# A change to a kernel

A Trainium2 kernel in raw Bass. Each change is traced through the code before it is run; then its result is given, and at the end why.

## The inputs

From the reference program:

~~~python
D_MODEL = 1024
BATCH = 1
SEQ = 256
DEPTH = 1
DEC_BATCH = 8
DEC_SEQ = 1
PAST_LEN = 2048
PAGE_SIZE = 128
N_MEM = 256
CHUNK = 128
A_GROUPS = 4
A_GROUP_DIM = 128
A_WIDTH = A_GROUPS * A_GROUP_DIM
B_PAIRS = ((128, 1), (512, 4), (2048, 16))
B_HEADS_PER_GROUP = 4
B_HEADS = B_HEADS_PER_GROUP * len(B_PAIRS)
B_HEAD_DIM = 64
B_WIDTH = B_HEADS * B_HEAD_DIM
B_OUT = B_HEADS_PER_GROUP * B_HEAD_DIM
BAND_BLOCK = 128
C_HEADS = 4
C_HEAD_DIM = 128
C_WIDTH = C_HEADS * C_HEAD_DIM
N_BRANCH = 3
REL_BUCKETS = 32
REL_MAX_DIST = 2048
N_EXPERTS = 32
TOP_K = 4
D_FF = D_MODEL
SWIGLU_LIMIT = 7.0
SWIGLU_ALPHA = 1.702
MOE_BLOCK = 128
EPS = 1e-6
NEG_INF = -1e30
IN_SPLITS = (B_WIDTH, 2 * B_WIDTH, 3 * B_WIDTH, 3 * B_WIDTH + A_WIDTH, 3 * B_WIDTH + 2 * A_WIDTH, 3 * B_WIDTH + 2 * A_WIDTH + C_WIDTH)
IN_WIDTH = 3 * B_WIDTH + 2 * A_WIDTH + C_WIDTH + N_BRANCH * D_MODEL
kernel_name = 'hybrid_gmlp_dilated_moe_step'
~~~

The reference program's inputs, by name, type and shape:

~~~text
x_prompt: float32 [1, 256, 1024]
x_sample: float32 [8, 1, 1024]
cache_win0_kv: float32 [1, 8, 128, 2, 4, 64]
cache_win1_kv: float32 [1, 8, 512, 2, 4, 64]
cache_win2_kv: float32 [1, 8, 2048, 2, 4, 64]
cache_mem_kv: float32 [1, 8, 256, 2, 4, 128]
mem_prompt: float32 [1, 256, 1024]
rel_bias: float32 [32, 12]
norm_mix: float32 [1, 1024]
norm_mem: float32 [1, 1024]
w_in: float32 [1, 1024, 6912]
ln_v_g: float32 [1, 512]
ln_v_b: float32 [1, 512]
w_spatial: float32 [1, 4, 128, 128]
b_spatial: float32 [1, 4, 128]
w_mem_kv: float32 [1, 1024, 1024]
w_branch_a: float32 [1, 512, 1024]
w_branch_b: float32 [1, 256, 1024]
w_branch_c: float32 [1, 512, 1024]
w_out: float32 [1, 1024, 1024]
norm_ffn: float32 [1, 1024]
w_router: float32 [1, 1024, 32]
b_router: float32 [1, 32]
w_gate_up: float32 [1, 32, 1024, 2048]
b_gate_up: float32 [1, 32, 2048]
w_down: float32 [1, 32, 1024, 1024]
b_down: float32 [1, 32, 1024]
norm_final: float32 [1024]
~~~

## The kernel

This version passes the check below. Parts that the changes do not touch are left out, as marked.

~~~python
import math
from contextlib import ExitStack
import concourse.bass as bass
import numpy as np
from concourse import mybir
F32 = mybir.dt.float32
F32R = mybir.dt.float32r
BF16 = mybir.dt.bfloat16
I32 = mybir.dt.int32
U32 = mybir.dt.uint32
ALU = mybir.AluOpType
ACT = mybir.ActivationFunctionType
AX = mybir.AxisListType
P = 128
D = 1024
KD = D // P
SEQ = 256
NS = 8
NT = SEQ + NS
TILES = ((0, 128), (128, 128), (256, NS))
PAIRS = ((128, 1), (512, 4), (2048, 16))
NG = len(PAIRS)
HPG = 4
NH = NG * HPG
HD = 64
BW = NH * HD
REL_BUCKETS = 32
REL_MAX_DIST = 2048
AG = 4
NM = 256
CH = 4
CD = 128
E = 32
TOPK = 4
EPS = 1e-6
NEG = -1e30
LIMIT = 7.0
ALPHA = 1.702
C_SCALE = 1.0 / math.sqrt(CD)
B_SCALE = 1.0 / math.sqrt(HD)
SLOTS = 64
PASSES = -(-NT // SLOTS)
CHUNKS = KD + KD // 2
RAW = 8
HALVES = 2 * KD
SPLIT = 4
PARTS = 3
HANK = 384
QO, KO, VO, UO, ZO, CO, GO = 0, BW, 2 * BW, 3 * BW, 3 * BW + 512, 3 * BW + 1024, 3 * BW + 1536
def t5_bucket(dist):
    dist = np.maximum(np.asarray(dist), 0)
    exact = REL_BUCKETS // 2
    ratio = np.log(np.maximum(dist, exact) / exact) / math.log(REL_MAX_DIST / exact)
    large = np.minimum(exact + (ratio * (REL_BUCKETS - exact)).astype(np.int32), REL_BUCKETS - 1)
    return np.where(dist < exact, dist, large).astype(np.int32)
# ... lines 56 to 76 left out
    def cols(w, a, b):
        return w[0, :, a:b].rearrange("(k p) c -> p k c", p=P)
    def whole(w, p):
        return w[0].rearrange("(k p) c -> p k c", p=p)
# ... lines 81 to 126 left out
ROTATING = {"vec", "wsp", "rel", "sbias", "memT", "kc", "xT", "vc", "kct", "q", "k", "v", "kt", "qc", "qs", "qcs", "vts",
            "selfb", "sk", "skc", "zv", "zu", "vat", "sp", "p", "g", "ssum", "sv", "wo", "hT", "rt", "pos"}
LAST_USE = {("kc", 3): 0, ("vc", 1): 1, ("q", 3): 2, ("k", 1): 3, ("k", 5): 4, ("v", 2, 0): 5, ("v", 2, 1): 6, ("qc", 3): 7,
# ... lines 130 to 136 left out
def here(nc):
    return nc.sbuf_base
def build(nc, I, C, O):
# ... lines 140 to 145 left out
    with ExitStack() as ctx:
        def sb(name, shape, dt=F32):
            return ctx.enter_context(nc.sbuf_tensor(name, shape, dt))
        def sem(name):
            return ctx.enter_context(nc.semaphore(name))
        scratch = sb("scratch", [P, 4 * 2048])
        split = nc.alloc_sbuf_tensor_at("split", [P, SPLIT, 2, D], F32R, offset=here(nc) - 4 * 2048 * 4)
        ring = sb("ring", [P, 8 * 2048])
        def block_view(name, p=P):
            n = block_at[name] % 4
            k = blocks[block_at[name]][1].shape[1]
            c = blocks[block_at[name]][1].shape[2]
            return ring[0:p, n * 4096:n * 4096 + k * c].rearrange("p (k c) -> p k c", k=k)
        def chunk_slot(k):
            return 2 + k % 4 if k < KD else (k - 2) % RAW
        def chunk_view(k):
            s = chunk_slot(k)
            return ring[:, s * 2048:(s + 1) * 2048]
        kv_b = [scratch[:, n * 1792:n * 1792 + 768].rearrange("p (g c) -> p g c", g=NG) for n in range(2)]
        kv_c = [scratch[:, n * 1792 + 768:(n + 1) * 1792].rearrange("p (t c) -> p t c", t=2) for n in range(2)]
        probs = [scratch[:, 3584 + n * 768:3584 + (n + 1) * 768] for n in range(2)]
        probs_t = [scratch[:, 5120 + n * 768:5120 + (n + 1) * 768] for n in range(2)]
# ... lines 168 to 171 left out
        merged_at = here(nc)
# ... lines 173 to 182 left out
        kc = sb("kc", [P, CH * NM + 2 * 1024])
# ... lines 184 to 187 left out
        bT_all = sb("bT", [P, HPG * NT])
# ... lines 189 to 192 left out
        ident, triu, before, flip, valid = (sq[:, 0:P], sq[:, P:2 * P], sq[:, 2 * P:3 * P], sq[:, 3 * P:4 * P],
                                            sq[:, 4 * P:4 * P + 3])
# ... lines 195 to 210 left out
        flat = merged[:, :, :].rearrange("p k t -> p (k t)")
# ... lines 212 to 226 left out
        br = sb("br", [P, E])
        flat_qk = qk[:, :, :].rearrange("p a b -> p (a b)")
        xr = flat_qk[:, 0:3 * D].rearrange("p (t c) -> p t c", t=3)
        h_low = flat_qk[0:SLOTS, 0:2 * D]
        gate = flat_qk[0:SLOTS, 2 * D:3 * D]
        xparts = kvt[:].bitcast(BF16).rearrange("p (a t c) -> p a t c", a=PARTS, t=3)
        brow = kc[0:E, 0:3 * D]
        up, sig, y_tok = (kc[0:SLOTS, n * D:(n + 1) * D] for n in range(3))
        bias = va[:, :, :].rearrange("p t c -> p (t c)").bitcast(BF16)
        gfin = qcT[:, :, :].rearrange("p a b -> p (a b)")[:, 0:D]
        gT = bT_all[0:SLOTS, 0:NT]
        sel_g = bT_all[:, 264:456].rearrange("p (t s) -> p t s", t=3)
        sel_p = bT_all[:, 456:552].bitcast(BF16).rearrange("p (t s) -> p t s", t=3)
        sel_b = bT_all[:, 552:616].bitcast(BF16)
        xg = wsp[:, :, :].rearrange("p a b -> p (a b)").rearrange("p (k s) -> p k s", k=KD)
        xsplit = nc.alloc_sbuf_tensor_at("xsplit", [P, KD, 2 * SLOTS], F32R, offset=merged_at)
        actT = flat[:, 1024:1536].rearrange("p (k s) -> p k s", k=KD)
        small = uT[:, :, :].rearrange("p a b -> p (a b)")
        lg = small[:, 0:96].rearrange("p (t e) -> p t e", t=3)
        mx8 = small[:, 96:120].rearrange("p (t e) -> p t e", t=3)
# ... lines 247 to 251 left out
        gw = small[:, 672:768].rearrange("p (t e) -> p t e", t=3)
        posm = small[:, 768:768 + 99].rearrange("p (t e) -> p t e", t=3)
# ... lines 254 to 257 left out
        psum = ctx.enter_context(nc.psum_tensor("psum", [P, 8 * 512], F32))
        bank = [psum[:, n * 512:(n + 1) * 512] for n in range(4)]
        wide = [psum[:, (4 + 2 * n) * 512:(6 + 2 * n) * 512] for n in range(2)]
        p_h, p_y, p_x, p_s = psum[:, 0:4 * 512], wide[0], wide[0][:, 0:512], (wide[1][:, 0:512], wide[1][:, 512:1024])
        rel_rows = nc.dram_tensor("rel_rows", [NG, HPG, HANK], F32)
        s_sq, s_vecr, s_wsp, s_rel, s_sels, s_lnw, s_bsp, s_w00 = (sem("in_" + n) for n in (
            "square", "vectors", "wsp", "rel", "sample", "lnw", "bsp", "w00"))
# ... lines 265 to 267 left out
        s_chunk_in = [sem(f"chunk_in{n}") for n in range(RAW)]
        s_down_used = sem("down_used")
# ... lines 270 to 277 left out
        s_kvout, s_kvcout, s_vaout = sem("out_kv"), sem("out_memkv"), sem("out_chunk_v")
# ... lines 279 to 282 left out
        s_tmax, s_texp = sem("top_shifted"), sem("top_exp")
        s_accout = sem("experts_summed")
        s_dve, s_act = sem("dve_step"), sem("act_step")
        s_p, s_pg, s_selb, s_gath, s_xf, s_xhi, s_xg, s_hi, s_lo, s_split_used, s_low, s_gate, s_sig, s_actv, s_aturn, s_actT, s_ytok, \
            s_gturn, s_gT, s_scat, s_acc, s_loop, s_y, s_upg = (sem("moe_" + n) for n in (
                "select", "gated_select", "bias_select", "gathered", "x_rows", "x_high", "x_split", "high", "low", "split_used",
                "h_low", "gate", "sigmoid", "act", "act_turned", "actT", "y_tok", "g_turned", "gT", "scattered", "added", "dve_step", "y", "up_times_gate"))
        s_bhi, s_bmid, s_bias, s_bres, s_parts, s_pstep = (sem("bias_" + n) for n in ("high", "mid", "done", "rest", "x_parts", "x_step"))
        s_iota = sem("iota")
        s_carry = sem("waits_carried")
        s_finj, s_fin, s_finT = sem("final_turned"), sem("final_rows"), sem("final_added")
        def taken(eng, *s):
            eng.wait_ge(s_taken[job[s] % 3], job[s] // 3 + 1)
        block = ctx.enter_context(nc.Block())
        @block.sync
        def _(sp):
# ... lines 299 to 308 left out
            def shift(g, bs):
                w = PAIRS[g][0]
                src = caches[g][0, bs, 1:w].rearrange("b w a h c -> b (w a h c)")
                dst = O[6 + g][0, bs, 0:w - 1].rearrange("b w a h c -> b (w a h c)")
                sp.dma_start(dst, src).then_inc(s_copy, 16)
# ... lines 314 to 328 left out
            def chunk(e, k):
                s = chunk_slot(k)
                if k < KD:
                    src = I["w_gate_up"][0, e, k * P:(k + 1) * P, :]
                    dst = chunk_view(k)
                else:
                    r = (k - KD) * 2 * P
                    src = I["w_down"][0, e, r:r + 2 * P, :].rearrange("(j p) c -> p j c", p=P)
                    dst = chunk_view(k).rearrange("p (j c) -> p j c", j=2)
                sp.dma_start(dst, src).then_inc(s_chunk_in[s], 16)
            def chunk_dyn(e, k):
                s = chunk_slot(k)
                if k < KD:
                    src = I["w_gate_up"][0, bass.ds(e, 1), k * P:(k + 1) * P, :].rearrange("e p c -> p (e c)")
                    dst = chunk_view(k)
                else:
                    r = (k - KD) * 2 * P
                    src = I["w_down"][0, bass.ds(e, 1), r:r + 2 * P, :].rearrange("e (j p) c -> p (e j) c", p=P)
                    dst = chunk_view(k).rearrange("p (j c) -> p j c", j=2)
                sp.dma_start(dst, src).then_inc(s_chunk_in[s], 16)
            ORDER = (0, 1, 2, 3, 4, 5, 8, 9, 10, 11, 6, 7)
            for k in ORDER:
                if k < KD and k >= 4:
                    sp.wait_ge(s_lo, 2 * (k - 3))
                else:
                    sp.wait_ge(s_job, last_job[{2: 17, 4: 18, 6: 19, 0: 20}[chunk_slot(k) // 2 * 2]])
                chunk(0, k)
            def one_expert(n32, e):
                for k in ORDER:
                    if k >= KD:
                        sp.wait_ge(s_down_used, n32 * 4 + (k - KD + 1 - 4))
                    elif k >= 4:
                        sp.wait_ge(s_lo, n32 * HALVES + 2 * (k - 3))
                    else:
                        sp.wait_ge(s_lo, n32 * HALVES + (2 * (k + 5) - HALVES))
                    chunk_dyn(e, k)
            with sp.Fori(1, E) as e:
                one_expert(e, e)
            sp.wait_ge(s_done["posm"], 1)
            flag = sp.value_load(over[0:1, 0:1], min_val=0, max_val=NT)
            with sp.If(flag > SLOTS):
# ... lines 370 to 390 left out
            def stream(n):
                b, a = n % NS, n // NS
                if n >= 2:
                    pool.wait_ge(s_kv_used, n - 1)
                for g, (w, dil) in enumerate(PAIRS):
                    src = caches[g][0, b, :, a].rearrange("(j r) h c -> j r (h c)", r=dil)[:, 0, :]
                    pool.dma_start(kv_b[n % 2][:, g, :], src).then_inc(s_kvin[n % 2], 16)
                src = I["cache_mem_kv"][0, b, :, a].rearrange("(t p) h c -> p t (h c)", p=P)
                pool.dma_start(kv_c[n % 2], src).then_inc(s_kvin[n % 2], 16)
# ... lines 400 to 425 left out
        def _(pe):
            def mm(out, lhsT, rhs, start=True, stop=True, **kw):
                return nc.tensor.matmul(out, lhsT, rhs, start=start, stop=stop, **kw)
            def turn(out, in_, n):
                return nc.tensor.transpose(out, in_, ident[0:n, 0:n])
            landed = set()
            def weights(name):
                n = block_at[name]
                if name not in landed:
                    pe.wait_ge(s_block_in[n % 4], 16 * (n // 4 + 1))
                    landed.add(name)
                return block_view(name, blocks[n][1].shape[0])
            def wide_tile(out, w, m, rhs, kn=KD):
                for k in range(kn):
                    last = mm(out, w[:, k, m * P:(m + 1) * P], rhs[:, k, :], k == 0, k == kn - 1)
                return last
            def row_tile(out, lhs, w, t, n):
                t0, tn = TILES[t]
                for k in range(KD):
                    last = mm(out[0:tn, 0:n], lhs[:, k, t0:t0 + tn], w[:, k, 0:n], k == 0, k == KD - 1)
                return last
            pe.wait_ge(s_sq, 16)
            pe.wait_ge(s_done["ones"], 2)
            for s in steps:
# ... lines 450 to 624 left out
                elif kind == "hT":
                    k, = a
                    pe.wait_ge(s_done["xr"], 1)
                    for t, (t0, tn) in enumerate(TILES):
                        last = turn(o[:, t0:t0 + tn], xr[0:tn, t, k * P:(k + 1) * P], tn)
# ... lines 630 to 641 left out
                    last.then_inc(s_job, 1)
            for n in range(len(job) - 3, len(job)):
                pe.wait_ge(s_taken[n % 3], n // 3 + 1)
            def gather(count):
                pe.wait_ge(s_p, count)
                for k in range(KD):
                    for i in range(3 * PARTS):
                        t, tn = i // PARTS, TILES[i // PARTS][1]
                        last = mm(p_x[:, k * SLOTS:(k + 1) * SLOTS], xparts[0:tn, i % PARTS, t, k * P:(k + 1) * P], sel_p[0:tn, t, :],
                                  i == 0, i == 3 * PARTS - 1)
                last.then_inc(s_gath, 1)
            def scatter(n33, c):
                if c >= 2:
                    pe.wait_ge(s_acc, n33 * KD + (c - 1))
                mm(p_s[c % 2][:, 0:NT], y_tok[:, c * P:(c + 1) * P], gT).then_inc(s_scat, 1)
            def one_pass(b):
                gather(b * (E + 1) + 1)
                with pe.Fori(0, E) as i:
                    n33 = b * (E + 1) + i
                    n32 = b * E + i
                    for q in range(HALVES):
                        k, half = q // 2, q % 2
                        ho = p_h[:, half * D:(half + 1) * D]
                        if q == 0:
                            pe.wait_ge(s_xg, n33 + 1)
                        if q == 1:
                            pe.wait_ge(s_ytok, n33 + 1)
                            pe.wait_ge(s_gT, n33 + 1)
                        if 1 <= q <= KD:
                            scatter(n33, q - 1)
                        if q == KD + 4:
                            pe.wait_ge(s_acc, n33 * KD + KD)
                            pe.wait_ge(s_pg, n32 + 1)
                            pe.sem_inc(s_carry, 1)
                            for t, (t0, tn) in enumerate(TILES):
                                last = turn(p_s[1][0:SLOTS, t0:t0 + tn], sel_g[0:tn, t, :], tn)
                            last.then_inc(s_gturn, 1)
                        pe.wait_ge(s_lo, n32 * HALVES + (q + 1))
                        for part in range(2):
                            for n in range(2):
                                cs = slice(n * 512, (n + 1) * 512)
                                last = mm(ho[:, cs], xsplit[:, k, :], split[:, q % SPLIT, part, cs], k == 0 and part == 0,
                                          k == KD - 1 and part == 1, skip_group_check=True)
                        last.then_inc(s_split_used, 1)
                        if q == HALVES // 2:
                            pe.wait_ge(s_selb, n32 + 1)
                            for n in range(4):
                                mm(p_h[:, n * 512:(n + 1) * 512], sel_b[0:PARTS * E, :], bias[0:PARTS * E, n * 512:(n + 1) * 512], False, False,
                                   skip_group_check=True)
                    gather(n33 + 2)
                    pe.wait_ge(s_actv, n32 + 1)
                    pe.sem_inc(s_carry, 1)
                    for k in range(KD):
                        last = turn(p_s[0][:, k * SLOTS:(k + 1) * SLOTS], gate[:, k * P:(k + 1) * P], SLOTS)
                    last.then_inc(s_aturn, 1)
                    pe.wait_ge(s_actT, n32 + 1)
                    pe.wait_ge(s_xf, n33 + 2)
                    for k in range(KD):
                        c = KD + k // 2
                        if k % 2 == 0:
                            pe.wait_ge(s_chunk_in[chunk_slot(c)], n32 * 16 + 16)
                        w = chunk_view(c).rearrange("p (j c) -> p j c", j=2)[:, k % 2, :]
                        for n in range(2):
                            cs = slice(n * 512, (n + 1) * 512)
                            last = mm(p_y[0:SLOTS, cs], actT[:, k, :], w[:, cs], k == 0, k == KD - 1, skip_group_check=True)
                        if k == 0:
                            for n in range(2):
                                cs = slice(n * 512, (n + 1) * 512)
                                mm(p_y[0:SLOTS, cs], sel_b[0:PARTS * E, 0:SLOTS], bias[0:PARTS * E, 2 * D + n * 512:2 * D + (n + 1) * 512],
                                   False, False, skip_group_check=True)
                        if k % 2:
                            last.then_inc(s_down_used, 1)
                    pe.wait_ge(s_down_used, n32 * 4 + 4)
                    pe.sem_inc(s_y, 1)
                last33 = b * (E + 1) + E
                pe.wait_ge(s_ytok, last33 + 1)
                pe.wait_ge(s_gT, last33 + 1)
                for c in range(KD):
                    scatter(last33, c)
# ... lines 721 to 734 left out
        def _(dve):
            done = [0]
            def seq(ins):
                done[0] += 1
                ins.then_inc(s_dve, 1)
                dve.wait_ge(s_dve, done[0])
            def rms_scale(r, n, count):
                dve.wait_ge(s_ss, count)
                nc.vector.tensor_scalar(r, r, 1.0 / n, EPS, ALU.mult, ALU.add).then_inc(s_ms, 1)
            V = nc.vector
# ... lines 745 to 763 left out
            for s in steps:
# ... lines 765 to 769 left out
                    def ready(n=n):
                        dve.wait_ge(s_job, n + 1)
                    def own(n=n):
                        dve.wait_ge(s_taken[n % 3], n // 3 + 1)
# ... lines 774 to 952 left out
                elif kind == "g":
# ... lines 954 to 960 left out
                    if br_ == "a":
                        if m == 0:
                            taken(dve, "kct", 1)
                        V.tensor_scalar(merged[:, m, :], tmp[i % 2], 0.5, None, ALU.mult).then_inc(s_done["merged"], 1)
                    else:
                        seq(V.scalar_tensor_tensor(merged[:, m, :], tmp[i % 2], 0.5, merged[:, m, :], ALU.mult, ALU.add))
                        dve.sem_inc(s_done["merged"], 1)
                elif kind == "wo":
# ... lines 969 to 972 left out
                    xs = x1[0:tn, t, n2 * 512:(n2 + 1) * 512]
                    V.tensor_tensor(xs, xs, o[0:tn, :], ALU.add).then_inc(free, 1)
                elif kind == "norm_f":
                    rms_scale(stat[:, 24:27], D, 8)
                    dve.wait_ge(s_rt, 4)
                    seq(V.reciprocal(stat[:, 24:27], stat[:, 24:27]))
                    for t, (_, tn) in enumerate(TILES):
                        seq(V.tensor_scalar(xr[0:tn, t, :], x1[0:tn, t, :], stat[0:tn, 24 + t:25 + t], None, ALU.mult))
                    dve.sem_inc(s_done["xr"], 1)
                    seq(V.memset(small[:, 0:880], 0.0))
                    seq(V.memset(sel_b, 0.0))
                elif kind == "bias":
                    dve.wait_ge(s_bhi, 1)
                    V.tensor_tensor(brow, brow, bias[0:E, :], ALU.subtract).then_inc(s_bres, 1)
                    dve.wait_ge(s_bmid, 2)
                    V.tensor_tensor(bias[2 * E:3 * E, :], brow, flat_qk.bitcast(BF16)[0:E, 0:3 * D], ALU.subtract).then_inc(s_bias, 1)
                elif kind == "hT":
                    k, = a
                    ready()
                    V.tensor_scalar(merged[:, k, :], o[:, 0:NT], g_ffn[:, k:k + 1], None, ALU.mult).then_inc(free, 1)
                elif kind == "rt":
                    t, = a
# ... lines 995 to 999 left out
                elif kind == "top":
# ... lines 1001 to 1003 left out
                    seq(V.tensor_copy(idf, idx[:]))
                    V.tensor_tensor(gk, mx8[:, :, 0:TOPK], mx8[:, :, 0:1].to_broadcast([P, 3, TOPK]), ALU.subtract).then_inc(s_tmax, 1)
                    dve.wait_ge(s_texp, 1)
                    seq(V.tensor_reduce(gsum, gk, AX.X, ALU.add))
# ... lines 1008 to 1017 left out
                elif kind == "pos":
                    ready()
                    seq(V.memset(posm, -1.0))
                    seq(V.scalar_tensor_tensor(posm[:, :, 0:E], o[:, 0:3 * E].rearrange("p (t e) -> p t e", t=3), 1.0, msk, ALU.add, ALU.mult))
                    seq(V.tensor_scalar(posm[:, :, 0:E], posm[:, :, 0:E], -1.0, None, ALU.add))
                    seq(V.tensor_reduce(most, o[0:1, 3 * E:4 * E], AX.X, ALU.max))
                    V.tensor_copy(over[:], most).then_inc(free, 1)
                    own()
                    dve.sem_inc(s_done["posm"], 1)
# ... lines 1027 to 1029 left out
            for n in range(2):
                dve.wait_ge(s_pstep, n + 1)
                for t, (_, tn) in enumerate(TILES):
                    ins = V.tensor_tensor(xr[0:tn, t, :], xr[0:tn, t, :], xparts[0:tn, n, t, :], ALU.subtract)
                    done[0] += 1
                    ins.then_inc(s_dve, 1)
                dve.wait_ge(s_dve, done[0])
                dve.sem_inc(s_parts, 1)
            dve.wait_ge(s_pstep, 3)
            STEPS = 3
            def select_p(b, e):
                first = iota[:, b * SLOTS:(b + 1) * SLOTS] if isinstance(b, int) else iota[:, bass.ds(b * SLOTS, SLOTS)]
                place = posm[:, :, e:e + 1] if isinstance(e, int) else posm[:, :, bass.ds(e, 1)]
                V.tensor_tensor(sel_p, first.unsqueeze(1).to_broadcast([P, 3, SLOTS]), place.to_broadcast([P, 3, SLOTS]),
                                ALU.is_equal).then_inc(s_p, 1)
            def take_x(n33):
                dve.wait_ge(s_gath, n33 + 1)
                V.tensor_tensor(xg, p_x.rearrange("p (k s) -> p k s", k=KD), g_ffn.unsqueeze(2).to_broadcast([P, KD, SLOTS]),
                                ALU.mult).then_inc(s_xf, 1)
            def split_x(n33):
                dve.wait_ge(s_xhi, n33 + 1)
                V.tensor_tensor(xsplit[:, :, SLOTS:2 * SLOTS], xg, xsplit[:, :, 0:SLOTS].bitcast(F32), ALU.subtract).then_inc(s_xg, 1)
            def add_up(n33, c):
                dve.wait_ge(s_scat, n33 * KD + (c + 1))
                V.tensor_tensor(acc[:, c, :], p_s[c % 2][:, 0:NT], acc[:, c, :], ALU.add).then_inc(s_acc, 1)
            def one_pass(b):
                select_p(b, 0)
                V.memset(gT, 0.0).then_inc(s_gT, 1)
                take_x(b * (E + 1))
                dve.wait_ge(s_xf, b * (E + 1) + 1)
                V.memset(p_y[0:SLOTS, :], 0.0).then_inc(s_y, 1)
                split_x(b * (E + 1))
                with dve.Fori(0, E) as i:
                    n33 = b * (E + 1) + i
                    n32 = b * E + i
                    step = [0]
                    def link(ins):
                        step[0] += 1
                        ins.then_inc(s_loop, 1)
                        dve.wait_ge(s_loop, n32 * STEPS + step[0])
                    for q in range(HALVES):
                        w = chunk_view(q // 2)[:, (q % 2) * D:(q % 2 + 1) * D]
                        dve.wait_ge(s_hi, n32 * HALVES + (q + 1))
                        V.tensor_tensor(split[:, q % SPLIT, 1, :], w, split[:, q % SPLIT, 0, :].bitcast(F32), ALU.subtract).then_inc(s_lo, 1)
                        if q == 3:
                            dve.wait_ge(s_p, n33 + 1)
                            V.tensor_tensor(sel_g, sel_p, gw[:, :, bass.ds(i, 1)].to_broadcast([P, 3, SLOTS]), ALU.mult).then_inc(s_pg, 1)
                            dve.wait_ge(s_y, n33 + 1)
                            V.tensor_copy(sel_b[0:PARTS * E, 0:SLOTS],
                                          expert_row[:, bass.ds(i, 1)].to_broadcast([PARTS * E, SLOTS])).then_inc(s_selb, 1)
                            dve.wait_ge(s_pg, n32 + 1)
                            select_p(b, i + 1)
                        if 5 <= q < 5 + KD:
                            add_up(n33, q - 5)
                    dve.wait_ge(s_low, n32 * 2 + 1)
                    link(V.tensor_tensor(gate, p_h[0:SLOTS, 0:D], h_low[:, 0:D], ALU.add))
                    V.tensor_scalar(gate, gate, LIMIT, None, ALU.min).then_inc(s_gate, 1)
                    dve.wait_ge(s_low, n32 * 2 + 2)
                    link(V.tensor_tensor(up, p_h[0:SLOTS, D:2 * D], h_low[:, D:2 * D], ALU.add))
                    link(V.tensor_scalar(up, up, LIMIT, -LIMIT, ALU.min, ALU.max))
                    dve.wait_ge(s_gate, n32 + 1)
                    V.scalar_tensor_tensor(up, up, 1.0, gate, ALU.add, ALU.mult).then_inc(s_upg, 1)
                    take_x(n33 + 1)
                    dve.wait_ge(s_upg, n32 + 1)
                    dve.wait_ge(s_sig, n32 + 1)
                    V.tensor_tensor(gate, up, sig, ALU.mult).then_inc(s_actv, 1)
                    split_x(n33 + 1)
                    assert step[0] == STEPS
                for c in range(KD):
                    add_up(b * (E + 1) + E, c)
                dve.wait_ge(s_acc, b * ((E + 1) * KD) + (E + 1) * KD)
            one_pass(0)
            flag = dve.value_load(over[0:1, 0:1], min_val=0, max_val=NT)
# ... lines 1103 to 1106 left out
            for t, (_, tn) in enumerate(TILES):
                dve.wait_ge(s_finj, t + 1)
                V.tensor_tensor(x1[0:tn, t, :], x1[0:tn, t, :], wide[t % 2][0:tn, :], ALU.add).then_inc(s_finT, 1)
            rms_scale(stat[:, 28:31], D, 11)
            dve.wait_ge(s_rt, 5)
# ... lines 1112 to 1117 left out
        def _(act):
            A = nc.scalar
            done = [0]
            def seq(ins):
                done[0] += 1
                ins.then_inc(s_act, 1)
                act.wait_ge(s_act, done[0])
# ... lines 1125 to 1139 left out
            def squares(dst, src, junk):
                A.activation(junk, src, ACT.Square, accum_out=dst).then_inc(s_ss, 1)
# ... lines 1142 to 1154 left out
            for s in steps:
# ... lines 1156 to 1160 left out
                    def take(out, in_, name, n=n, free=free):
                        act.wait_ge(s_job, n + 1)
                        A.copy(out, in_).then_inc(free, 1)
# ... lines 1164 to 1227 left out
                elif kind == "bias":
                    act.wait_ge(s_brow_in, 32)
                    act.wait_ge(s_vaout, 16)
                    mid = flat_qk.bitcast(BF16)[0:E, 0:3 * D]
                    A.copy(bias[0:E, :], brow).then_inc(s_bhi, 1)
                    act.wait_ge(s_bres, 1)
                    A.copy(mid, brow).then_inc(s_bmid, 1)
                    A.copy(bias[E:2 * E, :], brow).then_inc(s_bmid, 1)
                elif kind == "top":
                    act.wait_ge(s_tmax, 1)
                    A.activation(gk, gk, ACT.Exp).then_inc(s_texp, 1)
            act.wait_ge(s_kvout, 16 * 12)
            for n in range(PARTS):
                if n == 0:
                    act.wait_ge(s_done["xr"], 1)
                else:
                    act.wait_ge(s_parts, n)
                if n == 1:
                    taken(act, "hT", KD - 1)
                for t, (_, tn) in enumerate(TILES):
                    ins = A.copy(xparts[0:tn, n, t, :], xr[0:tn, t, :])
                ins.then_inc(s_pstep, 1)
            def high_x(n33):
                act.wait_ge(s_xf, n33 + 1)
                A.copy(xsplit[:, :, 0:SLOTS], xg).then_inc(s_xhi, 1)
            def take_y(n33):
                act.wait_ge(s_y, n33 + 1)
                A.copy(y_tok, p_y[0:SLOTS, :]).then_inc(s_ytok, 1)
            def one_pass(b):
                high_x(b * (E + 1))
                with act.Fori(0, E) as i:
                    n33 = b * (E + 1) + i
                    n32 = b * E + i
                    for q in range(HALVES):
                        k = q // 2
                        w = chunk_view(k)[:, (q % 2) * D:(q % 2 + 1) * D]
                        if q % 2 == 0:
                            act.wait_ge(s_chunk_in[chunk_slot(k)], n32 * 32 + 16 * (k // 4 + 1))
                        if q >= SPLIT:
                            act.wait_ge(s_split_used, n32 * HALVES + (q - SPLIT + 1))
                        A.copy(split[:, q % SPLIT, 0, :], w).then_inc(s_hi, 1)
                        if q == SPLIT - 1:
                            take_y(n33)
                    act.wait_ge(s_split_used, n32 * HALVES + (HALVES - 1))
                    A.copy(h_low[:, 0:D], p_h[SLOTS:2 * SLOTS, 0:D]).then_inc(s_low, 1)
                    act.wait_ge(s_split_used, n32 * HALVES + HALVES)
                    A.copy(h_low[:, D:2 * D], p_h[SLOTS:2 * SLOTS, D:2 * D]).then_inc(s_low, 1)
                    act.wait_ge(s_gate, n32 + 1)
                    A.activation(sig, gate, ACT.Sigmoid, scale=ALPHA).then_inc(s_sig, 1)
                    act.wait_ge(s_gturn, n32 + 1)
                    A.copy(gT, p_s[1][0:SLOTS, 0:NT]).then_inc(s_gT, 1)
                    high_x(n33 + 1)
                    act.wait_ge(s_aturn, n32 + 1)
                    A.copy(actT, p_s[0].rearrange("p (k s) -> p k s", k=KD)).then_inc(s_actT, 1)
                take_y(b * (E + 1) + E)
            one_pass(0)
            flag = act.value_load(over[0:1, 0:1], min_val=0, max_val=NT)
# ... lines 1285 to 1292 left out
_INS = ["x_prompt", "x_sample", "cache_win0_kv", "cache_win1_kv", "cache_win2_kv", "cache_mem_kv", "mem_prompt", "rel_bias", "norm_mix",
        "norm_mem", "w_in", "ln_v_g", "ln_v_b", "w_spatial", "b_spatial", "w_mem_kv", "w_branch_a", "w_branch_b", "w_branch_c", "w_out",
        "norm_ffn", "w_router", "b_router", "w_gate_up", "b_gate_up", "w_down", "b_down", "norm_final"]
_OUTS = [(1, SEQ, D), (NS, 1, D), (1, 1, 128, 2, HPG, HD), (1, 1, 256, 2, HPG, HD), (1, 1, 256, 2, HPG, HD), (1, 1, NM, 2, CH, CD),
         (1, NS, 128, 2, HPG, HD), (1, NS, 512, 2, HPG, HD), (1, NS, 2048, 2, HPG, HD), (1, NS, 1, AG, 128)]
def kernel(**inputs):
# ... lines 1299 to 1301 left out
    arrays, ins, consts = {}, {}, {}
    for name in _INS:
        a = np.ascontiguousarray(inputs[name])
        arrays[f"in_{name}"] = a
        ins[name] = nc.dram_tensor(f"in_{name}", a.shape, mybir.dt.from_np(a.dtype), kind="ExternalInput").ap()
    for name, a in shape_constants().items():
        arrays[f"const_{name}"] = a
        consts[name] = nc.dram_tensor(f"const_{name}", a.shape, F32, kind="ExternalInput").ap()
    outs = [nc.dram_tensor(f"out_{i}", shape, F32, kind="ExternalOutput").ap() for i, shape in enumerate(_OUTS)]
# ... lines 1311 to 1314 left out
~~~

## The check

Each version is built for the chip and then run in the instruction-level simulator with its race detector on. The run must end, and the outputs must be finite and agree with the reference within bounds. A version can fail by a data race, a semaphore race, a deadlock, NaN or inf, wrong values, a read of memory that it has not written, or a refusal by the build. The simulator fills memory that was never written with NaN and refuses most reads of bytes that still belong to an earlier tile. The race detector takes semaphore waits and drains, with what follows from them, as order. Queue order serves between TensorE's matmuls and transposes, except in the row-tile case below; on another engine it does not order a compute instruction's write after an earlier compute instruction's read, whatever the distance. It also counts as data races, when nothing orders them, two engines on one PSUM bank and 32-partition quadrant, reads included; two matmuls from different row tiles of one tiling mode into one bank and quadrant; and two Pool instructions in which different Q7 cores both read or both write the same 16 partitions, the cores being counted from each operand's start partition. A wait on an engine's compute instruction covers its earlier compute instructions. Most reads of SBUF or PSUM bytes last written under another tensor's name are refused, padding included.

## Change 1, to the kernel above

~~~diff
--- before.py
+++ after.py
@@ -44,6 +44,9 @@
 RAW = 8
 HALVES = 2 * KD
 SPLIT = 4
+DOWN = 4
+NATIVE = KD - DOWN
+SPLITS = HALVES + DOWN
 PARTS = 3
 HANK = 384
 QO, KO, VO, UO, ZO, CO, GO = 0, BW, 2 * BW, 3 * BW, 3 * BW + 512, 3 * BW + 1024, 3 * BW + 1536
@@ -161,6 +164,8 @@
         def chunk_view(k):
             s = chunk_slot(k)
             return ring[:, s * 2048:(s + 1) * 2048]
+        def split_source(q):
+            return chunk_view(q // 2)[:, (q % 2) * D:(q % 2 + 1) * D]
         kv_b = [scratch[:, n * 1792:n * 1792 + 768].rearrange("p (g c) -> p g c", g=NG) for n in range(2)]
         kv_c = [scratch[:, n * 1792 + 768:(n + 1) * 1792].rearrange("p (t c) -> p t c", t=2) for n in range(2)]
         probs = [scratch[:, 3584 + n * 768:3584 + (n + 1) * 768] for n in range(2)]
@@ -227,20 +232,20 @@
         br = sb("br", [P, E])
         flat_qk = qk[:, :, :].rearrange("p a b -> p (a b)")
         xr = flat_qk[:, 0:3 * D].rearrange("p (t c) -> p t c", t=3)
-        h_low = flat_qk[0:SLOTS, 0:2 * D]
-        gate = flat_qk[0:SLOTS, 2 * D:3 * D]
+        h_tok = flat_qk[:, 0:2 * D]
         xparts = kvt[:].bitcast(BF16).rearrange("p (a t c) -> p a t c", a=PARTS, t=3)
         brow = kc[0:E, 0:3 * D]
-        up, sig, y_tok = (kc[0:SLOTS, n * D:(n + 1) * D] for n in range(3))
+        gate, up, th_g, actT = (kc[:, n * 512:(n + 1) * 512].rearrange("p (k s) -> p k s", k=KD) for n in range(4))
+        y_tok = kc[:, 2 * D:3 * D]
         bias = va[:, :, :].rearrange("p t c -> p (t c)").bitcast(BF16)
         gfin = qcT[:, :, :].rearrange("p a b -> p (a b)")[:, 0:D]
-        gT = bT_all[0:SLOTS, 0:NT]
-        sel_g = bT_all[:, 264:456].rearrange("p (t s) -> p t s", t=3)
-        sel_p = bT_all[:, 456:552].bitcast(BF16).rearrange("p (t s) -> p t s", t=3)
-        sel_b = bT_all[:, 552:616].bitcast(BF16)
+        gT = bT_all[:, 0:NT]
+        sel_g = bT_all[:, 264:648].rearrange("p (t s) -> p t s", t=3)
+        sel_p = bT_all[:, 648:744].bitcast(BF16).rearrange("p (t s) -> p t s", t=3)
+        sel_b = bT_all[:, 744:808].bitcast(BF16)
         xg = wsp[:, :, :].rearrange("p a b -> p (a b)").rearrange("p (k s) -> p k s", k=KD)
         xsplit = nc.alloc_sbuf_tensor_at("xsplit", [P, KD, 2 * SLOTS], F32R, offset=merged_at)
-        actT = flat[:, 1024:1536].rearrange("p (k s) -> p k s", k=KD)
+        asplit = nc.alloc_sbuf_tensor_at("asplit", [P, KD, 2 * SLOTS], F32R, offset=merged_at + 4 * KD * 2 * SLOTS)
         small = uT[:, :, :].rearrange("p a b -> p (a b)")
         lg = small[:, 0:96].rearrange("p (t e) -> p t e", t=3)
         mx8 = small[:, 96:120].rearrange("p (t e) -> p t e", t=3)
@@ -258,7 +263,9 @@
         psum = ctx.enter_context(nc.psum_tensor("psum", [P, 8 * 512], F32))
         bank = [psum[:, n * 512:(n + 1) * 512] for n in range(4)]
         wide = [psum[:, (4 + 2 * n) * 512:(6 + 2 * n) * 512] for n in range(2)]
-        p_h, p_y, p_x, p_s = psum[:, 0:4 * 512], wide[0], wide[0][:, 0:512], (wide[1][:, 0:512], wide[1][:, 512:1024])
+        p_h, p_y, p_s = psum[:, 0:4 * 512], wide[0], (wide[1][:, 0:512], wide[1][:, 512:1024])
+        p_x = p_s[0]
+        p_hT = p_h.rearrange("p (a k s) -> p a k s", a=2, k=KD)
         rel_rows = nc.dram_tensor("rel_rows", [NG, HPG, HANK], F32)
         s_sq, s_vecr, s_wsp, s_rel, s_sels, s_lnw, s_bsp, s_w00 = (sem("in_" + n) for n in (
             "square", "vectors", "wsp", "rel", "sample", "lnw", "bsp", "w00"))
@@ -283,10 +290,10 @@
         s_tmax, s_texp = sem("top_shifted"), sem("top_exp")
         s_accout = sem("experts_summed")
         s_dve, s_act = sem("dve_step"), sem("act_step")
-        s_p, s_pg, s_selb, s_gath, s_xf, s_xhi, s_xg, s_hi, s_lo, s_split_used, s_low, s_gate, s_sig, s_actv, s_aturn, s_actT, s_ytok, \
+        s_p, s_pg, s_selb, s_gath, s_xf, s_xhi, s_xg, s_hi, s_lo, s_split_used, s_h, s_hturn, s_low, s_gate, s_th, s_actv, s_ahi, s_asplit, s_ytok, \
             s_gturn, s_gT, s_scat, s_acc, s_loop, s_y, s_upg = (sem("moe_" + n) for n in (
                 "select", "gated_select", "bias_select", "gathered", "x_rows", "x_high", "x_split", "high", "low", "split_used",
-                "h_low", "gate", "sigmoid", "act", "act_turned", "actT", "y_tok", "g_turned", "gT", "scattered", "added", "dve_step", "y", "up_times_gate"))
+                "h", "h_turned", "low_turned", "gate", "tanh", "act", "act_high", "act_split", "y_tok", "g_turned", "gT", "scattered", "added", "dve_step", "y", "up_times_gate"))
         s_bhi, s_bmid, s_bias, s_bres, s_parts, s_pstep = (sem("bias_" + n) for n in ("high", "mid", "done", "rest", "x_parts", "x_step"))
         s_iota = sem("iota")
         s_carry = sem("waits_carried")
@@ -346,21 +353,22 @@
                     src = I["w_down"][0, bass.ds(e, 1), r:r + 2 * P, :].rearrange("e (j p) c -> p (e j) c", p=P)
                     dst = chunk_view(k).rearrange("p (j c) -> p j c", j=2)
                 sp.dma_start(dst, src).then_inc(s_chunk_in[s], 16)
-            ORDER = (0, 1, 2, 3, 4, 5, 8, 9, 10, 11, 6, 7)
-            for k in ORDER:
+            for k in range(CHUNKS):
                 if k < KD and k >= 4:
                     sp.wait_ge(s_lo, 2 * (k - 3))
                 else:
                     sp.wait_ge(s_job, last_job[{2: 17, 4: 18, 6: 19, 0: 20}[chunk_slot(k) // 2 * 2]])
                 chunk(0, k)
             def one_expert(n32, e):
-                for k in ORDER:
-                    if k >= KD:
-                        sp.wait_ge(s_down_used, n32 * 4 + (k - KD + 1 - 4))
+                for k in range(CHUNKS):
+                    if k >= KD + DOWN // 2:
+                        sp.wait_ge(s_down_used, n32 * NATIVE + (2 * (k - KD + 1) - DOWN - NATIVE))
+                    elif k >= KD:
+                        sp.wait_ge(s_lo, n32 * SPLITS + (2 * (k + 1) - SPLITS))
                     elif k >= 4:
-                        sp.wait_ge(s_lo, n32 * HALVES + 2 * (k - 3))
+                        sp.wait_ge(s_lo, n32 * SPLITS + 2 * (k - 3))
                     else:
-                        sp.wait_ge(s_lo, n32 * HALVES + (2 * (k + 5) - HALVES))
+                        sp.wait_ge(s_lo, n32 * SPLITS + (2 * (k + 5) - SPLITS))
                     chunk_dyn(e, k)
             with sp.Fori(1, E) as e:
                 one_expert(e, e)
@@ -642,19 +650,23 @@
                     last.then_inc(s_job, 1)
             for n in range(len(job) - 3, len(job)):
                 pe.wait_ge(s_taken[n % 3], n // 3 + 1)
+            pe.sem_inc(s_split_used, SPLIT)
             def gather(count):
                 pe.wait_ge(s_p, count)
                 for k in range(KD):
-                    for i in range(3 * PARTS):
-                        t, tn = i // PARTS, TILES[i // PARTS][1]
-                        last = mm(p_x[:, k * SLOTS:(k + 1) * SLOTS], xparts[0:tn, i % PARTS, t, k * P:(k + 1) * P], sel_p[0:tn, t, :],
-                                  i == 0, i == 3 * PARTS - 1)
+                    ks, out = slice(k * P, (k + 1) * P), p_x[:, k * SLOTS:(k + 1) * SLOTS]
+                    for t in range(2):
+                        for n in range(PARTS):
+                            mm(out, xparts[:, n, t, ks], sel_p[:, t, :], t + n == 0, False)
+                    last = mm(out, xparts[0:PARTS * E, 0, 2, ks], sel_p[0:PARTS * E, 2, :], False, True)
                 last.then_inc(s_gath, 1)
             def scatter(n33, c):
                 if c >= 2:
                     pe.wait_ge(s_acc, n33 * KD + (c - 1))
                 mm(p_s[c % 2][:, 0:NT], y_tok[:, c * P:(c + 1) * P], gT).then_inc(s_scat, 1)
             def one_pass(b):
+                if not isinstance(b, int):
+                    pe.wait_ge(s_acc, b * ((E + 1) * KD))
                 gather(b * (E + 1) + 1)
                 with pe.Fori(0, E) as i:
                     n33 = b * (E + 1) + i
@@ -674,9 +686,9 @@
                             pe.wait_ge(s_pg, n32 + 1)
                             pe.sem_inc(s_carry, 1)
                             for t, (t0, tn) in enumerate(TILES):
-                                last = turn(p_s[1][0:SLOTS, t0:t0 + tn], sel_g[0:tn, t, :], tn)
+                                last = turn(p_s[1][:, t0:t0 + tn], sel_g[0:tn, t, :], tn)
                             last.then_inc(s_gturn, 1)
-                        pe.wait_ge(s_lo, n32 * HALVES + (q + 1))
+                        pe.wait_ge(s_lo, n32 * SPLITS + (q + 1))
                         for part in range(2):
                             for n in range(2):
                                 cs = slice(n * 512, (n + 1) * 512)
@@ -688,30 +700,40 @@
                             for n in range(4):
                                 mm(p_h[:, n * 512:(n + 1) * 512], sel_b[0:PARTS * E, :], bias[0:PARTS * E, n * 512:(n + 1) * 512], False, False,
                                    skip_group_check=True)
+                    for half in range(2):
+                        pe.wait_ge(s_h, n32 * 2 + (half + 1))
+                        pe.sem_inc(s_carry, 1)
+                        for k in range(KD):
+                            f = half * D + k * P
+                            last = turn(p_hT[:, half, k, :], h_tok[:, f:f + P], P)
+                        last.then_inc(s_hturn, 1)
                     gather(n33 + 2)
                     pe.wait_ge(s_actv, n32 + 1)
-                    pe.sem_inc(s_carry, 1)
-                    for k in range(KD):
-                        last = turn(p_s[0][:, k * SLOTS:(k + 1) * SLOTS], gate[:, k * P:(k + 1) * P], SLOTS)
-                    last.then_inc(s_aturn, 1)
-                    pe.wait_ge(s_actT, n32 + 1)
-                    pe.wait_ge(s_xf, n33 + 2)
-                    for k in range(KD):
+                    for n in range(2):
+                        mm(p_y[:, n * 512:(n + 1) * 512], sel_b[0:PARTS * E, :], bias[0:PARTS * E, 2 * D + n * 512:2 * D + (n + 1) * 512],
+                           True, False, skip_group_check=True)
+                    order = [DOWN] + list(range(DOWN)) + list(range(DOWN + 1, KD))
+                    for k in order:
                         c = KD + k // 2
-                        if k % 2 == 0:
-                            pe.wait_ge(s_chunk_in[chunk_slot(c)], n32 * 16 + 16)
-                        w = chunk_view(c).rearrange("p (j c) -> p j c", j=2)[:, k % 2, :]
-                        for n in range(2):
-                            cs = slice(n * 512, (n + 1) * 512)
-                            last = mm(p_y[0:SLOTS, cs], actT[:, k, :], w[:, cs], k == 0, k == KD - 1, skip_group_check=True)
-                        if k == 0:
+                        if k >= DOWN:
+                            if k % 2 == 0:
+                                pe.wait_ge(s_chunk_in[chunk_slot(c)], n32 * 16 + 16)
+                            w = chunk_view(c).rearrange("p (j c) -> p j c", j=2)[:, k % 2, :]
                             for n in range(2):
                                 cs = slice(n * 512, (n + 1) * 512)
-                                mm(p_y[0:SLOTS, cs], sel_b[0:PARTS * E, 0:SLOTS], bias[0:PARTS * E, 2 * D + n * 512:2 * D + (n + 1) * 512],
-                                   False, False, skip_group_check=True)
-                        if k % 2:
+                                last = mm(p_y[0:SLOTS, cs], actT[:, k, :], w[:, cs], False, k == KD - 1, skip_group_check=True)
                             last.then_inc(s_down_used, 1)
-                    pe.wait_ge(s_down_used, n32 * 4 + 4)
+                        else:
+                            q = HALVES + k
+                            if k == 0:
+                                pe.wait_ge(s_asplit, n32 + 1)
+                            pe.wait_ge(s_lo, n32 * SPLITS + (q + 1))
+                            for part in range(2):
+                                for n in range(2):
+                                    cs = slice(n * 512, (n + 1) * 512)
+                                    last = mm(p_y[:, cs], asplit[:, k, :], split[:, q % SPLIT, part, cs], False, False, skip_group_check=True)
+                            last.then_inc(s_split_used, 1)
+                    pe.wait_ge(s_down_used, n32 * NATIVE + NATIVE)
                     pe.sem_inc(s_y, 1)
                 last33 = b * (E + 1) + E
                 pe.wait_ge(s_ytok, last33 + 1)
@@ -976,6 +998,8 @@
                     rms_scale(stat[:, 24:27], D, 8)
                     dve.wait_ge(s_rt, 4)
                     seq(V.reciprocal(stat[:, 24:27], stat[:, 24:27]))
+                    dve.wait_ge(s_kvout, 16 * 12)
+                    seq(V.memset(xparts[0:PARTS * E, 0, 2, :], 0.0))
                     for t, (_, tn) in enumerate(TILES):
                         seq(V.tensor_scalar(xr[0:tn, t, :], x1[0:tn, t, :], stat[0:tn, 24 + t:25 + t], None, ALU.mult))
                     dve.sem_inc(s_done["xr"], 1)
@@ -1020,6 +1044,8 @@
                     seq(V.memset(posm, -1.0))
                     seq(V.scalar_tensor_tensor(posm[:, :, 0:E], o[:, 0:3 * E].rearrange("p (t e) -> p t e", t=3), 1.0, msk, ALU.add, ALU.mult))
                     seq(V.tensor_scalar(posm[:, :, 0:E], posm[:, :, 0:E], -1.0, None, ALU.add))
+                    for n in range(1, PARTS):
+                        seq(V.tensor_copy(posm[n * E:n * E + NS, 2, :], posm[0:NS, 2, :]))
                     seq(V.tensor_reduce(most, o[0:1, 3 * E:4 * E], AX.X, ALU.max))
                     V.tensor_copy(over[:], most).then_inc(free, 1)
                     own()
@@ -1057,7 +1083,7 @@
                 V.memset(gT, 0.0).then_inc(s_gT, 1)
                 take_x(b * (E + 1))
                 dve.wait_ge(s_xf, b * (E + 1) + 1)
-                V.memset(p_y[0:SLOTS, :], 0.0).then_inc(s_y, 1)
+                V.memset(p_y, 0.0).then_inc(s_y, 1)
                 split_x(b * (E + 1))
                 with dve.Fori(0, E) as i:
                     n33 = b * (E + 1) + i
@@ -1067,13 +1093,15 @@
                         step[0] += 1
                         ins.then_inc(s_loop, 1)
                         dve.wait_ge(s_loop, n32 * STEPS + step[0])
-                    for q in range(HALVES):
-                        w = chunk_view(q // 2)[:, (q % 2) * D:(q % 2 + 1) * D]
-                        dve.wait_ge(s_hi, n32 * HALVES + (q + 1))
+                    def low(q, w):
+                        dve.wait_ge(s_hi, n32 * SPLITS + (q + 1))
                         V.tensor_tensor(split[:, q % SPLIT, 1, :], w, split[:, q % SPLIT, 0, :].bitcast(F32), ALU.subtract).then_inc(s_lo, 1)
+                    for q in range(SPLITS - 1):
+                        low(q, split_source(q))
                         if q == 3:
                             dve.wait_ge(s_p, n33 + 1)
-                            V.tensor_tensor(sel_g, sel_p, gw[:, :, bass.ds(i, 1)].to_broadcast([P, 3, SLOTS]), ALU.mult).then_inc(s_pg, 1)
+                            V.tensor_tensor(sel_g.rearrange("p t (a s) -> p t a s", a=2), sel_p.unsqueeze(2).to_broadcast([P, 3, 2, SLOTS]),
+                                            gw[:, :, bass.ds(i, 1)].unsqueeze(3).to_broadcast([P, 3, 2, SLOTS]), ALU.mult).then_inc(s_pg, 1)
                             dve.wait_ge(s_y, n33 + 1)
                             V.tensor_copy(sel_b[0:PARTS * E, 0:SLOTS],
                                           expert_row[:, bass.ds(i, 1)].to_broadcast([PARTS * E, SLOTS])).then_inc(s_selb, 1)
@@ -1081,18 +1109,22 @@
                             select_p(b, i + 1)
                         if 5 <= q < 5 + KD:
                             add_up(n33, q - 5)
+                    hi, lo = slice(0, SLOTS), slice(SLOTS, 2 * SLOTS)
                     dve.wait_ge(s_low, n32 * 2 + 1)
-                    link(V.tensor_tensor(gate, p_h[0:SLOTS, 0:D], h_low[:, 0:D], ALU.add))
-                    V.tensor_scalar(gate, gate, LIMIT, None, ALU.min).then_inc(s_gate, 1)
+                    link(V.tensor_tensor(gate, p_hT[:, 0, :, hi], gate, ALU.add))
+                    V.tensor_scalar(gate, gate, LIMIT, 0.5, ALU.min, ALU.mult).then_inc(s_gate, 1)
                     dve.wait_ge(s_low, n32 * 2 + 2)
-                    link(V.tensor_tensor(up, p_h[0:SLOTS, D:2 * D], h_low[:, D:2 * D], ALU.add))
+                    link(V.tensor_tensor(up, p_hT[:, 1, :, hi], up, ALU.add))
                     link(V.tensor_scalar(up, up, LIMIT, -LIMIT, ALU.min, ALU.max))
                     dve.wait_ge(s_gate, n32 + 1)
                     V.scalar_tensor_tensor(up, up, 1.0, gate, ALU.add, ALU.mult).then_inc(s_upg, 1)
+                    dve.wait_ge(s_upg, n32 + 1)
+                    dve.wait_ge(s_th, n32 + 1)
+                    V.scalar_tensor_tensor(actT, th_g, 1.0, up, ALU.add, ALU.mult).then_inc(s_actv, 1)
+                    dve.wait_ge(s_ahi, n32 + 1)
+                    V.tensor_tensor(asplit[:, :, lo], actT, asplit[:, :, hi].bitcast(F32), ALU.subtract).then_inc(s_asplit, 1)
+                    low(SPLITS - 1, split_source(SPLITS - 1))
                     take_x(n33 + 1)
-                    dve.wait_ge(s_upg, n32 + 1)
-                    dve.wait_ge(s_sig, n32 + 1)
-                    V.tensor_tensor(gate, up, sig, ALU.mult).then_inc(s_actv, 1)
                     split_x(n33 + 1)
                     assert step[0] == STEPS
                 for c in range(KD):
@@ -1246,39 +1278,45 @@
                     taken(act, "hT", KD - 1)
                 for t, (_, tn) in enumerate(TILES):
                     ins = A.copy(xparts[0:tn, n, t, :], xr[0:tn, t, :])
+                if n > 0:
+                    ins = A.copy(xparts[n * E:n * E + NS, 0, 2, :], xr[0:NS, 2, :])
                 ins.then_inc(s_pstep, 1)
             def high_x(n33):
                 act.wait_ge(s_xf, n33 + 1)
                 A.copy(xsplit[:, :, 0:SLOTS], xg).then_inc(s_xhi, 1)
             def take_y(n33):
                 act.wait_ge(s_y, n33 + 1)
-                A.copy(y_tok, p_y[0:SLOTS, :]).then_inc(s_ytok, 1)
+                A.copy(y_tok, p_y).then_inc(s_ytok, 1)
             def one_pass(b):
                 high_x(b * (E + 1))
                 with act.Fori(0, E) as i:
                     n33 = b * (E + 1) + i
                     n32 = b * E + i
-                    for q in range(HALVES):
-                        k = q // 2
-                        w = chunk_view(k)[:, (q % 2) * D:(q % 2 + 1) * D]
+                    def high(q):
                         if q % 2 == 0:
-                            act.wait_ge(s_chunk_in[chunk_slot(k)], n32 * 32 + 16 * (k // 4 + 1))
-                        if q >= SPLIT:
-                            act.wait_ge(s_split_used, n32 * HALVES + (q - SPLIT + 1))
-                        A.copy(split[:, q % SPLIT, 0, :], w).then_inc(s_hi, 1)
+                            k = q // 2
+                            act.wait_ge(s_chunk_in[chunk_slot(k)], n32 * 32 + 16 * (k // 4 + 1) if k < KD else n32 * 16 + 16)
+                        act.wait_ge(s_split_used, n32 * SPLITS + (q + 1))
+                        A.copy(split[:, q % SPLIT, 0, :], split_source(q)).then_inc(s_hi, 1)
+                    for q in range(SPLITS - 1):
+                        high(q)
                         if q == SPLIT - 1:
                             take_y(n33)
-                    act.wait_ge(s_split_used, n32 * HALVES + (HALVES - 1))
-                    A.copy(h_low[:, 0:D], p_h[SLOTS:2 * SLOTS, 0:D]).then_inc(s_low, 1)
-                    act.wait_ge(s_split_used, n32 * HALVES + HALVES)
-                    A.copy(h_low[:, D:2 * D], p_h[SLOTS:2 * SLOTS, D:2 * D]).then_inc(s_low, 1)
+                    for half in range(2):
+                        act.wait_ge(s_split_used, n32 * SPLITS + (SPLIT + HALVES - 1 + half))
+                        A.copy(h_tok[:, half * D:(half + 1) * D], p_h[:, half * D:(half + 1) * D]).then_inc(s_h, 1)
+                    act.wait_ge(s_hturn, n32 * 2 + 1)
+                    A.copy(gate, p_hT[:, 0, :, SLOTS:2 * SLOTS]).then_inc(s_low, 1)
+                    act.wait_ge(s_hturn, n32 * 2 + 2)
+                    A.copy(up, p_hT[:, 1, :, SLOTS:2 * SLOTS]).then_inc(s_low, 1)
                     act.wait_ge(s_gate, n32 + 1)
-                    A.activation(sig, gate, ACT.Sigmoid, scale=ALPHA).then_inc(s_sig, 1)
+                    A.activation(th_g, gate, ACT.Tanh, scale=ALPHA).then_inc(s_th, 1)
                     act.wait_ge(s_gturn, n32 + 1)
-                    A.copy(gT, p_s[1][0:SLOTS, 0:NT]).then_inc(s_gT, 1)
+                    A.copy(gT, p_s[1][:, 0:NT]).then_inc(s_gT, 1)
+                    act.wait_ge(s_actv, n32 + 1)
+                    A.copy(asplit[:, :, 0:SLOTS], actT).then_inc(s_ahi, 1)
+                    high(SPLITS - 1)
                     high_x(n33 + 1)
-                    act.wait_ge(s_aturn, n32 + 1)
-                    A.copy(actT, p_s[0].rearrange("p (k s) -> p k s", k=KD)).then_inc(s_actT, 1)
                 take_y(b * (E + 1) + E)
             one_pass(0)
             flag = act.value_load(over[0:1, 0:1], min_val=0, max_val=NT)
~~~

### Trace

1. Hunks in order.
- Constants: `DOWN = 4`, `NATIVE = 4`, `SPLITS = 20`.
- `split_source(q)` names half of a ring chunk.
- SBUF views: `h_tok` in flat_qk; `gate, up, th_g, actT, y_tok` in kc; `gT, sel_g, sel_p, sel_b` in bT; `asplit` over merged.
- PSUM: `p_x` moves from bank 4 to bank 6, and `p_hT` views banks 0-3.
- Semaphores: sig, aturn and actT go; h, hturn, th, ahi and asplit come.
- SP: chunk order 0..11 with new thresholds.
- PE: `s_split_used` preset, packed gather, 128-wide gate turn, h turns, partly split down projection.
- DVE: xparts memset, posm copies, full `p_y` memset, `low`, new activation chain.
- ACT: extra xparts rows, `high`, token copies, tanh, asplit high part.

2. Sizes. kc has 1024 + 2048 = 3072 columns; four views of 512 and `y_tok` at 2048:3072 fill it exactly. bT has 4·264 = 1056: gT ends at 264, sel_g at 648, sel_p at 744 (192 bf16), sel_b at 808 (128 bf16). merged holds 8·264 = 2112 floats; xsplit takes 0:1024 and asplit 1024:2048, within it. Another view could lie at flat[1536:2048], but the lines that would place one are left out and give no evidence. The semaphore tuple has 26 variables and 26 names.

3. Does anything read asplit under a foreign name? ACT writes `asplit[:, :, 0:SLOTS]`, then DVE, after `s_ahi`, reads that half and writes the other. PE reads after `s_asplit`. All bytes read are written under `asplit` first.

4. Ring slots. Chunks 0-7 use slots 2..5 twice, and chunks 8, 9, 10, 11 use 6, 7, 0, 1. For n32=1, chunk 0 waits s_lo 20+10-20 = 10, the lows of old chunk 4 (q=8,9). Chunk 4 waits 22, the new q=0,1. Chunk 8 waits 18, lows q=16,17. Chunk 9 waits 20. Chunk 10 waits s_down_used 4+6-8 = 2. With PE order 4,0,1,2,3,5,6,7 the second increment is k=5, the last reader of chunk 10. Chunk 11 waits 4, after k=6,7. For n32=31 the same offsets hold. ACT reads of the ring precede `s_hi`, which DVE waits on before `s_lo`.

5. Split slots. PE presets 4, then adds 20 per expert. ACT `high(q)` waits n32·20+q+1. For n32=0, q=4 needs 5, which is PE's q=0. q=16 needs 17, PE's q=12, the earlier user of slot 0. q=19 needs 20, PE's q=15. For n32=1, q=0 needs 21, PE's use 16. The preset precedes every matmul increment on PE, and the s_taken waits before it do not depend on later ACT work. Slot reuse is ordered for both halves because DVE's low write follows `s_hi`.

6. Does the end of an expert form a cycle? ACT finishes high(18), needing PE q=14, and copies p_h halves after counts 19 and 20, that is q=14 and q=15. PE turns each half after `s_h`, gathers after s_p n33+2 (issued at DVE q=3), and waits s_actv. DVE needs s_low, s_th and s_ahi; ACT supplies these after hturn, s_gate and s_actv. The gturn wait is met at PE q=12. ACT then does high(19), DVE does low(19), and take_x needs the gather already issued. high_x follows take_x. PE's k=3 waits s_lo 20. No edge returns.

7. First trip elsewhere: PE q=1 waits s_ytok 1, and ACT does take_y after high(3), whose threshold 4 is preset. DVE at q=3 needs s_p and s_y, both from its own earlier instructions. For expert 1, s_y 2 comes once s_down_used reaches 4. Last-issued k=7 closes all p_y matmuls, since the Trainium skill's tensor engine page says matmuls complete in program order.

8. Bank 6 now serves gather and even scatters. PE waits s_acc n33·8+8 at q=12, so add_up(6) has read it before the gather. The next scatter is after s_xg, which follows take_x on DVE. After the last expert, scatter waits s_ytok 33; ACT's high_x waited s_xf first, covering take_x. On a second pass PE waits `b * ((E + 1) * KD)` before gathering. Bank 7's turn and the gT copy are disjoint from bank 6.

9. Banks 0-3. ACT copies half 0 (banks 0,1) after q=14 while q=15 writes banks 2,3. The turn of half 0 writes banks 0,1 while ACT reads 2,3. ACT copies transposed gate after hturn 1; DVE reads banks 0,1 only after s_low. The next expert's q=0 waits a later s_lo, after all DVE reads. Each turn overwrites a finished region and k=0 starts afresh, so has_written state causes no loss.

10. p_y flags. The bias matmul starts each bank over all four quadrants; sel_b columns 64:128 are zero from `V.memset(sel_b, 0.0)`. The later matmuls have start False. As the Trainium skill states for PSUM, they add where bits are set, native rows 0:64 included. Mixed M does not clear anything. Rows 64:128 carry asplit-low products, and gT repeats the gate in both halves, so scatter sums them. The initial full p_y and gT memsets cover the first scatter.

11. Gather packing. For t=2 rows 0:8, 32:40 and 64:72 hold the three parts. ACT writes the extra rows under steps 1 and 2, before the s_pstep increment. DVE waits s_pstep 3 before select_p. posm rows 32:40 and 64:72 are copied from 0:8, all 33 columns. Could garbage enter from the other rows of 96? xparts there is zero from the memset, and sel_p is a comparison result, so the products are zero. The memset precedes s_done["xr"], hence ACT. Its s_kvout wait equals ACT's later one; who issues those DMAs is left out, so a cycle there cannot be shown.

12. Arithmetic. gate becomes min(g,7)/2; tanh(ALPHA·gate) = tanh(ALPHA·g/2). (1+tanh)·(up+1)·g/2 equals (up+1)·g·sigmoid(ALPHA·g). Three `link` calls match STEPS.

13. In-place hazards. ACT overwrites gate, up and th_g only in the next expert, after its wait on s_actv, which covers DVE's reads. DVE rewrites actT after s_y at q=3, so PE's and DVE's old reads are closed. h_tok is rewritten after both hturn waits. sel_p changes after s_gath, and sel_g after the turn.

14. Legality. The DVE gate addition has one PSUM input. sel_g uses three free dimensions on operands. Partition starts 32 and 64 are single-input copies on quadrant starts. PE turns are fp32, 128 by 128. K=96 matmuls start at partition 0. No refusal is seen.

15. Weighing: no fault is found in the printed lines. The riskiest new access is the gather into bank 6, shared with scatter; it is closed by `pe.wait_ge(s_acc, n33 * KD + KD)` on one side and s_xg or s_ytok on the other. Remaining doubt lies in left-out views of merged and in the early s_kvout wait. The forecast is a pass.

Verdict before the run: it passes the check (chance of passing: 80 in 100).

### Result

The version passed the check.

## Why change 1 passed

A near version failed with a data race:

~~~text
RaceCondition: Single-core race (core 0)
WRITE(split_49) without proper synchronization with prior op READ(split_49) which is PE instruction #1343, but this WRITE is only synchronized with PE instructions through #1338.
Prior Instruction I-2359 :  PE Matmult wait:S[moe_low]>=R[PE_tmp_2356] out=[dt.float32@psum_set+2048:[[4096, 128], [1, 512]]] in=[dt.float32r@split_49_set:[[8192, 128], [1, 512]], dt.float32r@asplit_51_set:[[1024, 128], [1, 128]]] start_tensor_calc=False stop_tensor_calc=False tile_size=(128, 128) tile_position=(0, 0) 
[cut]
~~~

From that version to this one:

~~~diff
--- before.py
+++ after.py
@@ -651,4 +651,5 @@
             for n in range(len(job) - 3, len(job)):
                 pe.wait_ge(s_taken[n % 3], n // 3 + 1)
+            pe.sem_inc(s_split_used, SPLIT)
             def gather(count):
                 pe.wait_ge(s_p, count)
@@ -1296,6 +1297,5 @@
                             k = q // 2
                             act.wait_ge(s_chunk_in[chunk_slot(k)], n32 * 32 + 16 * (k // 4 + 1) if k < KD else n32 * 16 + 16)
-                        if q >= SPLIT:
-                            act.wait_ge(s_split_used, n32 * SPLITS + (q - SPLIT + 1))
+                        act.wait_ge(s_split_used, n32 * SPLITS + (q + 1))
                         A.copy(split[:, q % SPLIT, 0, :], split_source(q)).then_inc(s_hi, 1)
                     for q in range(SPLITS - 1):
@@ -1304,5 +1304,5 @@
                             take_y(n33)
                     for half in range(2):
-                        act.wait_ge(s_split_used, n32 * SPLITS + (HALVES - 1 + half))
+                        act.wait_ge(s_split_used, n32 * SPLITS + (SPLIT + HALVES - 1 + half))
                         A.copy(h_tok[:, half * D:(half + 1) * D], p_h[:, half * D:(half + 1) * D]).then_inc(s_h, 1)
                     act.wait_ge(s_hturn, n32 * 2 + 1)
~~~

The easiest place to break was the wrap of `split` from one expert to the next. In the kernel before the change, ACT's `act.wait_ge(s_split_used, n32 * HALVES + HALVES)` before the second `h_low` copy covered all 16 uses, so `if q >= SPLIT` could skip the first four waits. Here four more uses, q = 16 to 19, follow the `h_tok` copies, whose waits reach only q = 15.

The near version kept that skip. Its message names a PE read of `split` with `asplit` as the other operand, writing at psum+2048, the start of `p_y`. That is a split down-projection matmul, the first of its k because it carries the `moe_low` wait. The write is likely ACT's `A.copy(split[:, q % SPLIT, 0, :], split_source(q))` in the next expert, in slot 0, since no offset is printed.

This version presets `pe.sem_inc(s_split_used, SPLIT)` and waits `n32 * SPLITS + (q + 1)` for every q. For expert 1, q = 0 needs 21: the preset 4 plus 17 uses, the seventeenth being q = 16. The first expert's q = 0 to 3 need 1 to 4, which the preset supplies. The `h_tok` waits rise by 4 to match. The deciding rule, that such a write needs a wait covering the read, comes from the check's race detector and its message.

On a chip. No chip run of this version is shown, and a pass in the simulator leaves that open.

The trace in hindsight. Step 5 decided it: "q=0 needs 21, PE's use 16" is exactly the cross-expert wait that the near version lacked, and it also placed the preset before every matmul increment. One detail of step 14 was false: "PE turns are fp32, 128 by 128" does not hold for the third `sel_g` turn, whose input is 8 rows by 128, and the verdict did not depend on it. No other false step was found. Step 15 ranked the bank 6 gather as riskiest; the near run shows that the `split` wrap was a real break point, which step 5 had closed. The doubt in step 11 about DVE's earlier `s_kvout` wait rested on left-out lines, as did the doubt in step 2 about other views over `merged`. The pass settles both for the simulated run: no deadlock and no refused or racing access appeared there.

To carry over. When a change adds uses of a rotating buffer after the point where a wait used to cover the whole round, recount the first slots of the next loop trip against the last new readers, and check that a preset shifts every threshold on that semaphore.
